# A change to a kernel

A Trainium2 kernel in raw Bass. Each change is traced through the code before it is run; then its result is given, and at the end why.

## The inputs

From the reference program:

~~~python
D_MODEL = 1024
BATCH = 1
SEQ = 1024
DEPTH = 1
DEC_BATCH = 1
DEC_SEQ = 256
PAST_LEN = 128
D_MIX = D_MODEL
HEAD_DIM = 64
D_ATTN = D_MIX // 2
N_HEADS = D_ATTN // HEAD_DIM
N_KV_HEADS = 2
Q_PER_KV = N_HEADS // N_KV_HEADS
D_KV = N_KV_HEADS * HEAD_DIM
D_CONV = D_MIX - D_ATTN
CONV_WIDTH = 31
CONV_PAD = CONV_WIDTH // 2
D_IN = D_ATTN + 2 * D_KV + 2 * D_CONV
N_EXPERTS = 16
CAPACITY_FACTOR = 2
D_EXPERT = D_MODEL
GRID_W = 64
ROPE_THETA = 10000.0
ROPE_AXIS_DIM = HEAD_DIM // 2
Q_BLOCK = 128
EPS = 1e-6
kernel_name = "hybrid_conformer_axialgqa_ec_moe_encoder"
_drawn_inputs = setup_inputs
def setup_inputs(seed: int = 0) -> dict:
    key = jax.random.key(seed)
    ks = jax.random.split(key, 24)
    f32 = jnp.float32
    nrm = lambda k, shape, sc: jax.random.normal(k, shape, f32) * sc
    D = D_MODEL
    return {
        "x_prompt": nrm(ks[0], (BATCH, SEQ, D), 1.0),
        "x_sample": nrm(ks[1], (DEC_BATCH, DEC_SEQ, D), 1.0),
        "c_prompt": nrm(ks[2], (BATCH, D), 1.0),
        "c_sample": nrm(ks[3], (DEC_BATCH, D), 1.0),
        "ada_w": nrm(ks[4], (DEPTH, D, 6 * D), 0.5 * D ** -0.5),
        "ada_b": nrm(ks[5], (DEPTH, 6 * D), 0.02),
        "norm_mix": 1.0 + nrm(ks[6], (DEPTH, D), 0.05),
        "w_in": nrm(ks[7], (DEPTH, D, D_IN), D ** -0.5),
        "q_norm": 1.0 + nrm(ks[8], (DEPTH, HEAD_DIM), 0.05),
        "k_norm": 1.0 + nrm(ks[9], (DEPTH, HEAD_DIM), 0.05),
        "conv_w": nrm(ks[10], (DEPTH, CONV_WIDTH, 1, D_CONV), CONV_WIDTH ** -0.5),
        "conv_b": nrm(ks[11], (DEPTH, D_CONV), 0.02),
        "conv_ln_g": 1.0 + nrm(ks[12], (DEPTH, D_CONV), 0.05),
        "conv_ln_b": nrm(ks[13], (DEPTH, D_CONV), 0.02),
        "w_out": nrm(ks[14], (DEPTH, D_MIX, D), D_MIX ** -0.5),
        "norm_ffn": 1.0 + nrm(ks[15], (DEPTH, D), 0.05),
        "w_router": nrm(ks[16], (DEPTH, D, N_EXPERTS), D ** -0.5),
        "w_gate": nrm(ks[17], (DEPTH, N_EXPERTS, D, D_EXPERT), D ** -0.5),
        "w_up": nrm(ks[18], (DEPTH, N_EXPERTS, D, D_EXPERT), D ** -0.5),
        "w_down": nrm(ks[19], (DEPTH, N_EXPERTS, D_EXPERT, D), D_EXPERT ** -0.5),
    }
def setup_inputs(seed=0):
    import zlib
    import numpy as np
    out = dict(_drawn_inputs(seed))
    spreads = {}
    factors = {'ada_b': 3.94,
     'norm_mix': 6.786,
     'q_norm': 8.0,
     'k_norm': 8.0,
     'conv_b': 8.0,
     'conv_ln_g': 7.046,
     'conv_ln_b': 8.0,
     'norm_ffn': 5.212}
    for name, (base, spread) in spreads.items():
        noise = np.random.default_rng([zlib.crc32(name.encode()), seed]).standard_normal(out[name].shape)
        drawn = base * np.exp(spread * noise) if base else spread * noise
        out[name] = __import__('jax').numpy.asarray(drawn.astype(out[name].dtype))
    for name, factor in factors.items():
        out[name] = (out[name] * factor).astype(out[name].dtype)
    return out
~~~

## The kernel

This version passes the check below. Parts that the changes do not touch are left out, as marked.

~~~python
from contextlib import ExitStack
import numpy as np
import concourse.bass as bass
from concourse import mybir
F32 = mybir.dt.float32
F32R = mybir.dt.float32r
U32 = mybir.dt.uint32
ACT = mybir.ActivationFunctionType
ALU = mybir.AluOpType
AX = mybir.AxisListType
P = 128
D = 1024
KC = D // P
SP_TOK, SS_TOK = 1024, 256
TOK = SP_TOK + SS_TOK
NT = TOK // P
NPAIR = NT // 2
HD = 64
NH = 8
NKV = 2
QPK = NH // NKV
DA = NH * HD
DKV = NKV * HD
DC = D - DA
CC = DC // P
TAPS = 31
# ... lines 27 to 35 left out
A_PROMPT = PAD
A_SAMPLE = PAD + SP_TOK + 2 * PAD
# ... lines 38 to 48 stand in the diff
ADA_SETS = ((SHIFT1, 4), (GATE1, 4), (SCALE2, 4))
ROW_C, ROW_NMIX, ROW_NFFN, ROW_CB, ROW_LG, ROW_LB, ROW_AB = 0, 16, 24, 32, 36, 40, 44
ROWS = ROW_AB + 48
def encoder_layer(nc, x_p, x_s, c_p, c_s, ada_w, ada_b, norm_mix, w_in, q_norm, k_norm, conv_w, conv_b,
# ... lines 53 to 58 left out
    Z1 = small + 16384
    Z2 = Z1 + 81920
    Z3 = Z2 + 93184
    at = {"small": small}
    def put(name, shape, dt, offset):
        return nc.alloc_sbuf_tensor_at(name, shape, dt, offset=offset)
# ... lines 65 to 71 left out
    ones = keep("ones", [P, P])
# ... lines 73 to 75 left out
    mod = keep("mod", [P, 6 * KC, 2])
    a1 = keep("a1", [P, KC, 2])
    a2 = keep("a2", [P, KC, 2])
    ss_x = keep("ss_x", [P, 2])
# ... lines 80 to 86 left out
    eps_col = keep("eps_col", [P, 1])
# ... lines 88 to 96 left out
    rope_c = put("rope_c", [P, 8, 2, HD], F32, at["small"])
    rope_s = put("rope_s", [P, 8, 2, HD], F32, at["small"] + 4096)
    gate1_row = put("gate1_row", [P, 2, D], F32, at["small"])
    assert at["small"] + 8192 <= Z1, at["small"] + 8192 - Z1
    x_in = put("x_in", [P, 2, D], F32, Z1)
    h_t = put("h_t", [P, 2, KC, 2 * P], F32, Z1 + 8192)
    w_in_sb = put("w_in_sb", [P, KC, D_IN], F32, Z1 + 24576)
    ada = [put(f"ada{k}", [P, 4 * ADA_BLOCK], F32, Z2 + 8192 * k if k < KC - 1 else Z1 + 8192) for k in range(KC)]
    rows = put("rows", [ROWS, P], F32, Z3)
# ... lines 106 to 127 stand in the diff
    mix_t = put("mix_t", [P, CC, TOK], F32, Z1 + 57344)
# ... lines 129 to 137 stand in the diff
    h2_t = put("h2_t", [P, KC, 2 * P], F32, Z2 + 65536)
    w_hi = put("w_hi", [P, KC, D], F32R, Z2)
# ... lines 140 to 146 stand in the diff
    LOW2 = 32
    RANKED = LOW2 + NE
    aff_h = put("aff_h", [P, HT, 3, NE], F32, Z2 + 87040)
    aff_r = put("aff_r", [P, SS_TOK // P, NE], F32, Z2 + 87808)
    aff_p = put("aff_p", [RANKED, HALF], F32, Z1 + 77824)
# ... lines 152 to 187 left out
    with ExitStack() as ctx:
        two = [ctx.enter_context(nc.psum_tensor(f"banks{2 * i}", [P, 2, 512], F32)) for i in range(4)]
        def bank(k):
            return two[k // 2][:, k % 2, :]
# ... lines 192 to 200 left out
        x_loaded = sem("x_loaded")
# ... lines 202 to 215 left out
        x_squared = sem("x_squared")
# ... lines 217 to 234 left out
        high_ready = sem("high_ready")
# ... lines 236 to 244 left out
        turn_bank_free = sem("turn_bank_free")
# ... lines 246 to 251 left out
        centred = sem("centred")
        squared = sem("squared")
        var_ready = sem("var_ready")
        root_ready = sem("root_ready")
        inv_ready = sem("inv_ready")
        scaled = sem("scaled")
        conv_out = sem("conv_out")
# ... lines 259 to 339 left out
                order(("x", p), 4)
        order(("q", NPAIR - 1, 0), 3)
# ... lines 342 to 347 stand in the diff
        def a_cols(p):
            return A_SAMPLE if group(p) else A_PROMPT + 2 * P * p
        def attention_phases():
            n = 0
            for t0, nt in ((0, SP_TOK // P), (SP_TOK // P, SS_TOK // P)):
# ... lines 353 to 364 left out
        def last_tile(i, l, first):
            j, t0, _, s0 = phases[i]
            if first:
# ... lines 368 to 378 stand in the diff
            for r, src, n in ((ROW_C, c_p[0], KC), (ROW_C + KC, c_s[0], KC), (ROW_NMIX, norm_mix[0], KC),
                              (ROW_NFFN, norm_ffn[0], KC), (ROW_CB, conv_b[0], CC), (ROW_LG, ln_g[0], CC),
                              (ROW_LB, ln_b[0], CC), (ROW_AB, ada_b[0], 6 * KC)):
                sp.dma_start(rows[r:r + n, :], src.rearrange("(k q) -> k q", q=P)).then_inc(rows_loaded, 16)
            sp.dma_start(taps_row[:, :], conv_w[0, :, 0, :]).then_inc(rows_loaded, 16)
            ada_view = ada_w[0].rearrange("(k q) n -> k q n", q=P)
            def ada_cols(s):
                c, n = ADA_SETS[s]
                return slice(P * c, P * c + ADA_BLOCK * n)
# ... lines 388 to 394 stand in the diff
                    sp.dma_start(sin_sb[:, :, :], rope_sin.rearrange("(t q) i -> q t i", q=P)).then_inc(gains_loaded, 16)
            w_view = w_in[0].rearrange("(k q) n -> q k n", q=P)
            sp.dma_start(w_in_sb[:, :, NQKV:], w_view[:, :, NQKV:]).then_inc(wu_loaded, 16)
            sp.dma_start(w_in_sb[:, :, 0:NQKV], w_view[:, :, 0:NQKV]).then_inc(wqkv_loaded, 16)
            for r, c in ((0, GATE1), (4, GATE2)):
                sp.dma_start(bias_rows[r:r + 4, :], ada_b[0, P * c:P * c + D].rearrange("(b n) -> b n", b=4)).then_inc(bias_rows_loaded, 16)
            sp.dma_start(router[:, :, :], w_router[0].rearrange("(k q) e -> q k e", q=P)).then_inc(router_loaded, 16)
# ... lines 402 to 408 stand in the diff
            for k in range(KC):
                if k == 2:
                    sp.wait_ge(qkv_ready, 2 * NT)
                sp.dma_start(ada2[k][:, :], ada_view[k, :, ada_cols(1)]).then_inc(ada_loaded[k // 2], 16)
            for k in range(KC):
                if k < KC - 1:
                    sp.wait_ge(ada_used, (KC - 1) + k + 1)
                else:
# ... lines 417 to 423 stand in the diff
            down_view = w_down[0].rearrange("e (k q) n -> e q k n", q=P)
            def load_gate_up(e, h, before=None):
                for i in range(KC // 2):
                    if before is not None:
                        sp.wait_ge(chunk_used, before + KC * h + 2 * i + 2)
                    pair = slice(2 * i, 2 * i + 2)
                    sp.dma_start(raw[h][:, pair, 0:D // 2], gate_view[e, h, :, pair, :]).then_inc(raw_loaded[2 * h + i // 2], 16)
                    sp.dma_start(raw[h][:, pair, D // 2:D], up_view[e, h, :, pair, :]).then_inc(raw_loaded[2 * h + i // 2], 16)
            def load_down(e, before=None):
                for i in range(KC // 2):
                    if before is not None:
                        sp.wait_ge(chunk_used, before + 2 * KC + 2 * i + 2)
                    pair = slice(2 * i, 2 * i + 2)
                    sp.dma_start(raw[2][:, pair, :], down_view[e, :, pair, :]).then_inc(raw_loaded[4 + i // 2], 16)
            for p in range(NPAIR):
                if p == 0:
                    sp.wait_ge(conv_out, 3 * CC)
                    sp.wait_ge(out_copied, STEPS + 1)
                else:
                    sp.wait_ge(x1_ready, 2 * p)
                sp.dma_start(x_again[:, :, :], x_rows(p)).then_inc(x_reloaded, 16)
                if p == NPAIR - 1:
                    sp.wait_ge(mix_ready, NT)
# ... lines 447 to 463 left out
        def _(pool):
            pool.memset(ident[:, :], 0.0).then_inc(ident_made, 1)
            pool.memset(ones[:, :], 1.0).then_inc(fills_made, 1)
            pool.memset(eps_col[:, :], EPS).then_inc(fills_made, 1)
# ... lines 468 to 471 left out
            pool.memset(a_t[:, :, 0:A_PROMPT], 0.0).then_inc(fills_made, 1)
            pool.memset(a_t[:, :, A_PROMPT + SP_TOK:A_SAMPLE], 0.0).then_inc(fills_made, 1)
            pool.memset(a_t[:, :, A_SAMPLE + SS_TOK:A_ROW], 0.0).then_inc(fills_made, 1)
# ... lines 475 to 484 left out
            pool.memset(v_one[:, :, :, HD:HD + 1], 1.0).then_inc(fills_made, 1)
            for q in range(NT):
# ... lines 487 to 489 left out
                    pool.wait_ge(rotated, q)
                pool.tensor_tensor(sq[:, :, :], qk[a][:, :, :], qk[a][:, :, :], ALU.mult).then_inc(sq_ready, 1)
# ... lines 492 to 498 stand in the diff
                        last = pool.tensor_tensor(out[:, h0:h0 + nh, :, b], even[:, h0:h0 + nh, :, 1 - b], t, ALU.mult)
                last.then_inc(rot2_ready, 1)
# ... lines 501 to 507 left out
            j0, t0, _, _ = phases[0]
# ... lines 509 to 522 left out
            for span in range(len(SPANS)):
                pool.wait_ge(conv_done[span], CC * TAPS)
# ... lines 525 to 545 left out
            def expert(e, more):
# ... lines 547 to 555 left out
                pool.indirect_dma_start(y_s_strips, bass.IndirectOffsetOnAxis(i_now[:, 3:4], axis=0), ye_s[:, :], None,
                                        compute_op=ALU.add).then_inc(scattered, 16)
                pool.wait_ge(y_p_ready, e + 2)
                pool.sem_inc(pool_steps, 1)
                pool.indirect_dma_start(y_p[0], bass.IndirectOffsetOnAxis(i_now[:, 2:3], axis=0), ye_p[:, :], None,
                                        compute_op=ALU.add).then_inc(scattered, 16)
# ... lines 562 to 567 left out
        def _(act):
# ... lines 569 to 581 left out
            def square_x(p):
                act.wait_ge(x_loaded, 16 * (p + 1))
# ... lines 584 to 592 stand in the diff
                n = turn_at["x", p] + i
                act.wait_ge(t_ready[n % 2], n // 2 + 1)
# ... lines 595 to 605 stand in the diff
                    src = bank(n % 2)[0:HD, :].rearrange("d (h q) -> d h q", h=4)
                    last = act.activation(q_st[0:HD, t, 4 * i:4 * i + 4, :], src, ACT.Copy)
                else:
                    src = bank(n % 2)[0:HD, 0:NKV * P].rearrange("d (j q) -> d j q", j=NKV)
                    act.activation(k_hi[0:HD, :, P * t:P * (t + 1)], src, ACT.Copy)
                    last = act.activation(k_hi[HD:P, :, P * t:P * (t + 1)], src, ACT.Copy)
                last.then_inc(high_ready, 1)
            def copies(p, a):
# ... lines 614 to 616 left out
                    act.wait_ge(t_ready[n % 2], n // 2 + 1)
                act.wait_ge(qkv_ready, 2 * q + 1)
# ... lines 619 to 625 stand in the diff
            def sigmoid(p, i):
# ... lines 627 to 630 left out
                act.activation(sig[:, n % 2, :], bank(2 + n % 2)[:, 256:512], ACT.Sigmoid).then_inc(sig_ready, 1)
# ... lines 632 to 661 left out
            def squares(s):
                for c in range(CC):
# ... lines 664 to 672 stand in the diff
                    act.activation(c_t[s][:, c, :], c_t[s][:, c, :], ACT.Silu, scale=cols[:, ROW_LG + c:ROW_LG + c + 1],
                                   bias=cols[:, ROW_LB + c:ROW_LB + c + 1]).then_inc(conv_out, 1)
# ... lines 675 to 686 stand in the diff
                act.activation(probs[:, h % 2, 0:P * nk], two[h % 2][:, :, :].rearrange("p b n -> p (b n)")[:, 0:P * nk], ACT.Exp,
                               bias=negmax[:, h:h + 1]).then_inc(probs_ready, 1)
# ... lines 689 to 700 left out
            def high_weights(k):
                act.wait_ge(w_out_loaded, 16)
                act.wait_ge(q_copied, SP_TOK // P * NKV * QPK)
                act.activation(w_hi[:, k, :], w_out_sb[:, k, :], ACT.Copy).then_inc(w_hi_ready, 1)
            def tile_high(q):
# ... lines 706 to 712 stand in the diff
            exponent(0, 0, phases[0][2])
            for i, (j, t0, nt, s0) in enumerate(phases):
                def soft(l, first, last):
                    n = (l + s0) * QPK
                    nxt_nk = nt if not last else phases[i + 1][2] if i + 1 < len(phases) else None
                    for h in range(QPK):
# ... lines 719 to 723 left out
                        if h == 2 and not (first and i == 0):
                            mix_out(*last_tile(i, l, first))
                if t0 == 0:
# ... lines 727 to 738 stand in the diff
                            high_weights(k)
                    if j == 1:
# ... lines 741 to 751 stand in the diff
                act.wait_ge(x1_ready, q + 1)
# ... lines 753 to 757 left out
                act.activation(xn2[:, a, :], x1[:, a, :], ACT.Square, accum_out=ss_x[:, 0:1]).then_inc(x1_squared, 1)
                act.wait_ge(x1_squared, q + 1)
                act.activation(rt_x[:, 0:1], ss_x[:, 0:1], ACT.Sqrt, scale=1.0 / D, bias=eps_col[:, :]).then_inc(x1_root, 1)
            def h2_out(p):
                if p:
                    act.wait_ge(logits_ready, p)
                for i in range(0, 4, 2):
                    n = 4 * p + i
                    act.wait_ge(t2_ready[n % 2], n // 2 + 1)
                    for c in range(2):
                        k = 2 * i + c
                        last = act.activation(h2_t[:, k, :], bank(4 + n % 2)[:, 256 * c:256 * (c + 1)], ACT.Identity,
                                              scale=a2[:, k, group(p):group(p) + 1],
                                              bias=mod[:, SHIFT2 + k, group(p):group(p) + 1])
# ... lines 772 to 796 left out
            def split_high(e, c):
                ph, k = c // KC, c % KC
                act.wait_ge(raw_loaded[c // 4], (32 if ph == 2 else 64) * (e + 1))
                act.wait_ge(chunk_used, STREAM * e + c + 1)
                act.activation(high[c % RING][:, :], raw[ph][:, k, :], ACT.Copy).then_inc(hi_ready, 1)
# ... lines 802 to 804 left out
            def silu_rows(e, h):
                act.wait_ge(chunk_used, RING + STREAM * e + KC * (h + 1))
                act.activation(hid[:, 512 * h:512 * h + 512], bank(2 * h), ACT.Silu).then_inc(sil_ready, 1)
# ... lines 808 to 813 left out
            def strips_x(e):
                act.wait_ge(xs_turned, e + 1)
                for k in range(KC):
                    last = act.activation(xs_t[:, k, :], bank(7)[:, CAP_S * k:CAP_S * (k + 1)], ACT.Identity,
                                          scale=a2[:, k, 1:2], bias=mod[:, SHIFT2 + k, 1:2])
# ... lines 819 to 822 left out
            act.wait_ge(mix_ready, NT)
# ... lines 824 to 835 left out
            def expert(e, more):
# ... lines 837 to 839 left out
                split_high(e, 14)
                split_high(e, 15)
                silu_rows(e, 0)
                split_high(e, 16)
                split_high(e, 17)
# ... lines 845 to 855 stand in the diff
                if more:
                    x_high(e + 1, 0)
                    x_high(e + 1, 1)
                    for c in range(3):
                        split_high(e + 1, c)
# ... lines 861 to 867 left out
        def _(pe):
# ... lines 869 to 875 left out
            def mod_step(s, k, w, loaded):
                if s == 0 and k == 0:
                    pe.wait_ge(silu_ready, 1)
                if s and k == 0:
                    pe.wait_ge(rows_copied, s)
                pe.wait_ge(ada_loaded[k // 2], 32 * loaded)
                for j in range(ADA_SETS[s][1]):
                    last = pe.matmul(bank(2)[STRIP * j:STRIP * (j + 1), :], silu_pad[:, k, :], w[:, ADA_BLOCK * j:ADA_BLOCK * (j + 1)],
                                     start=(k == 0), stop=(k == KC - 1))
                last.then_inc(rows_ready if k == KC - 1 else ada_used, 1)
# ... lines 886 to 972 left out
            pe.wait_ge(qkv_copied, 2 * NT)
# ... lines 974 to 985 stand in the diff
                pe.matmul(out, ident[:, row:row + 1].to_broadcast([P, m]), mod_rows[:, c:c + n], start=True, stop=False)
                for i in range(n // 256):
                    last = pe.matmul(out[:, 256 * i:256 * (i + 1)], ident[0:8, bias_row + i:bias_row + i + 1].to_broadcast([8, m]),
                                     bias_rows[:, :], start=False, stop=(i == n // 256 - 1))
                return last
            def gate_row(n):
                g, half = n // 2, n % 2
                if n >= 2:
# ... lines 994 to 1000 stand in the diff
            for n in range(4):
                gate_row(n)
            for k in range(KC):
                mod_step(2, k, ada2[k], 3)
            pe.wait_ge(mod_ready, 2)
# ... lines 1006 to 1016 stand in the diff
                    pe.wait_ge(probs_ready, n - 1)
                k0 = P * t0
                for c in range(0, P * nk, 512):
                    w = min(512, P * nk - c)
                    for part, ks in enumerate((k_hi, k_lo)):
# ... lines 1022 to 1051 left out
            j0, t00, nt0, _ = phases[0]
            scores(0, 0, j0, t00, nt0, first=True)
            scores(1, 1, j0, t00, nt0, first=True)
            for i, (j, t0, nt, s0) in enumerate(phases):
# ... lines 1056 to 1072 left out
                if t0 == 0:
                    steps_of(pe, nt, attend)
# ... lines 1075 to 1090 stand in the diff
                    pe.wait_ge(mix_gated, q - 1)
                attn, conv = tile_parts(mix_lo, c_lo, q)
# ... lines 1093 to 1189 left out
            def gate_up(e, h, k):
                chunk(e, KC * h + k, x_hi[:, k, :], x_lo[:, k, :], 2 * h)
# ... lines 1192 to 1235 left out
            def expert(e, more):
# ... lines 1237 to 1246 left out
                gate_up(e, 1, 2)
                gate_up(e, 1, 3)
                turn_strips(e)
# ... lines 1250 to 1259 stand in the diff
                    pe.wait_ge(xs_scaled, e + 2)
                turn_hid(e, 1)
# ... lines 1262 to 1283 left out
        def _(dve):
# ... lines 1285 to 1292 left out
            for g in range(2):
# ... lines 1294 to 1299 left out
                for b in range(2):
                    dve.tensor_tensor(out_c[:, :, :, b], cos_sb[:, :, :], over_tiles(gain[:, :, b]), ALU.mult).then_inc(tables_ready, 1)
                dve.tensor_tensor(out_s[:, :, :, 0], sin_sb[:, :, :], over_tiles(ngain[:, :, 1]), ALU.mult).then_inc(tables_ready, 1)
                dve.tensor_tensor(out_s[:, :, :, 1], sin_sb[:, :, :], over_tiles(gain[:, :, 0]), ALU.mult).then_inc(tables_ready, 1)
            def norm_x(p):
                dve.wait_ge(x_root, p + 1)
                dve.reciprocal(rs_x[:, :], rt_x[:, :]).then_inc(x_recip, 1)
                dve.wait_ge(x_recip, p + 1)
                for a in range(2):
                    dve.tensor_scalar(x_in[:, a, :], x_in[:, a, :], rs_x[:, a:a + 1], None, ALU.mult).then_inc(x_normed, 1)
# ... lines 1310 to 1312 left out
            def mod_cols(s, turned=7):
                c0, nb = ADA_SETS[s]
                for j in range(nb):
                    c = c0 + 4 * j
                    bias = cols[:, ROW_AB + c:ROW_AB + c + 4].unsqueeze(2).to_broadcast([P, 4, 2])
# ... lines 1318 to 1322 left out
            def scale_of(out, norm_row, scale_col):
                gain = cols[:, norm_row:norm_row + KC].unsqueeze(2).to_broadcast([P, KC, 2])
                dve.scalar_tensor_tensor(out=out[:, :, :], in0=mod[:, scale_col:scale_col + KC, :], scalar=1.0, in1=gain,
                                         op0=ALU.add, op1=ALU.mult).then_inc(scale_ready, 1)
# ... lines 1327 to 1333 stand in the diff
                    k = 2 * i + c
                    last = dve.tensor_scalar(h_t[:, (p + 1) % 2, k, :], bank(n % 2)[:, 256 * c:256 * (c + 1)], a1[:, k, g:g + 1],
# ... lines 1336 to 1344 stand in the diff
                                             q_st[0:HD, t, 4 * i:4 * i + 4, :].bitcast(F32), ALU.subtract)
                else:
                    src = bank(n % 2)[0:HD, 0:NKV * P].rearrange("d (j q) -> d j q", j=NKV)
                    for lo in (0, HD):
# ... lines 1349 to 1351 left out
            def qk_norm(q):
                a = q % 2
                dve.wait_ge(sq_ready, q + 1)
                dve.tensor_reduce(ss_q[:, a, :], sq[:, :, :], AX.X, ALU.add).then_inc(sq_summed, 1)
                dve.wait_ge(q_root, q + 1)
                dve.reciprocal(rs_q[:, a, :], rt_q[:, a, :]).then_inc(q_recip, 1)
                dve.wait_ge(q_recip, q + 1)
                dve.tensor_tensor(qk[a][:, :, :], qk[a][:, :, :], rs_q[:, a, :].unsqueeze(2).to_broadcast([P, 10, HD]),
# ... lines 1360 to 1366 stand in the diff
                dve.tensor_tensor(qk[a][:, :, :], rot1[:, :, :], rot2[:, :, :], ALU.add).then_inc(rotated, 1)
# ... lines 1368 to 1374 stand in the diff
                if isinstance(k, int) and k == 0:
                    dve.tensor_scalar(c_t[s][:, c, :], a_t[:, c, o:o + n], taps[:, c, 0:1], cols[:, ROW_CB + c:ROW_CB + c + 1],
                                      ALU.mult, ALU.add).then_inc(conv_done[s], 1)
                else:
                    dve.wait_ge(conv_done[s], k * CC + (c + 1 - CC))
                    dve.scalar_tensor_tensor(out=c_t[s][:, c, :], in0=a_t[:, c, bass.ds(k + o, n)], scalar=taps[:, c, bass.ds(k, 1)],
                                             in1=c_t[s][:, c, :], op0=ALU.mult, op1=ALU.add).then_inc(conv_done[s], 1)
            def some_taps(s, first, last):
# ... lines 1383 to 1399 stand in the diff
                if p:
                    low_out(p - 1, 0, 0)
# ... lines 1402 to 1426 left out
                for i in range(3):
                    low_out(NPAIR - 1, a, i)
# ... lines 1429 to 1456 stand in the diff
            scale_of(a2, ROW_NFFN, SCALE2)
            def maximum(n, h, nk):
# ... lines 1459 to 1470 left out
            def divide(step):
                dve.wait_ge(weighed, step * QPK + 2 * QPK)
                o = bank(6)[:, 0:QPK * (HD + 1)].rearrange("q (h d) -> q h d", h=QPK)
                dve.reciprocal(rsum[:, :, :], o[:, :, HD:HD + 1]).then_inc(sums_inverted, 1)
                dve.wait_ge(sums_inverted, step + 1)
# ... lines 1476 to 1502 stand in the diff
                    step_taps(0)
                    maximum(n + 3, 3, nt)
# ... lines 1505 to 1511 left out
                    steps_of(dve, nt, between)
                elif j == 0:
# ... lines 1514 to 1524 stand in the diff
                    low_weights(7)
                    between(1, False, True)
# ... lines 1527 to 1529 left out
            def gate_mix(q):
# ... lines 1531 to 1536 left out
                dve.tensor_tensor(x1[:, a, :], two[a][:, :, :].rearrange("p b n -> p (b n)"), gate1_row[:, g, :], ALU.mult).then_inc(mix_gated, 1)
            def norm_x1(q):
                a = q % 2
                dve.wait_ge(x1_root, q + 1)
                dve.reciprocal(rs_x[:, 0:1], rt_x[:, 0:1]).then_inc(x1_recip, 1)
                dve.wait_ge(x1_recip, q + 1)
                dve.tensor_scalar(xn2[:, a, :], x1[:, a, :], rs_x[:, 0:1], None, ALU.mult).then_inc(xn2_ready, 1)
            def h2_out(p):
# ... lines 1545 to 1547 left out
                for i in range(1, 4, 2):
                    n = 4 * p + i
                    dve.wait_ge(t2_ready[n % 2], n // 2 + 1)
                    for c in range(2):
                        k = 2 * i + c
# ... lines 1553 to 1559 stand in the diff
            gate_mix(0)
            tile_low(2)
# ... lines 1562 to 1574 left out
            def shift_logits(g, lg, v, m):
# ... lines 1576 to 1578 left out
                dve.tensor_tensor(v, lg, m.unsqueeze(len(m.shape)).to_broadcast(list(v.shape)), ALU.subtract).then_inc(router_shifted, 1)
            def affinities(g, v, m, inv):
                dve.wait_ge(router_exp, g + 1)
                dve.tensor_reduce(m, v, AX.X, ALU.add).then_inc(router_sum, 1)
                dve.wait_ge(router_sum, g + 1)
                dve.reciprocal(inv, m).then_inc(router_inv, 1)
                dve.wait_ge(router_inv, g + 1)
                dve.tensor_tensor(v, v, inv.unsqueeze(len(inv.shape)).to_broadcast(list(v.shape)), ALU.mult).then_inc(aff_ready, 1)
# ... lines 1587 to 1758 left out
~~~

## The check

Each version is built for the chip and then run in the instruction-level simulator with its race detector on. The run must end, and the outputs must be finite and agree with the reference within bounds. A version can fail by a data race, a semaphore race, a deadlock, NaN or inf, wrong values, a read of memory that it has not written, or a refusal by the build. The simulator fills memory that was never written with NaN and refuses most reads of bytes that still belong to an earlier tile.

## Change 1, to the kernel above

~~~diff
--- before.py
+++ after.py
@@ -38,11 +38,9 @@
 A_LEN = A_SAMPLE + SS_TOK + PAD
 A_ROW = A_LEN + 4
 C_SAMPLE = SP_TOK + 2 * PAD
-SPANS = ((0, SP_TOK // 2), (SP_TOK // 2, SP_TOK // 2), (C_SAMPLE, SS_TOK))
-SPAN = SP_TOK // 2
+FIRST = 3 * P
+SPANS = ((C_SAMPLE, SS_TOK), (0, FIRST), (FIRST, SP_TOK - FIRST))
 PROMPT_TILES = SP_TOK // P
-STEP_TAPS = 2
-assert STEP_TAPS * 2 * PROMPT_TILES >= TAPS
 SHIFT1, SCALE1, GATE1, SHIFT2, SCALE2, GATE2 = (i * KC for i in range(6))
 ADA_BLOCK = 512
 STRIP = 32
@@ -106,22 +104,23 @@
     taps_row = put("taps_row", [TAPS, DC], F32, Z3 + 512)
     gains = put("gains", [P, 2, HD], F32, Z3 + 2560)
     ngains = put("ngains", [P, 2, HD], F32, Z3 + 3072)
-    cos_sb = put("cos_sb", [P, 8, HD // 2], F32, Z1 + 16384)
-    sin_sb = put("sin_sb", [P, 8, HD // 2], F32, Z1 + 17408)
+    cos_sb = put("cos_sb", [P, 8, HD // 2], F32, Z3 + 4096)
+    sin_sb = put("sin_sb", [P, 8, HD // 2], F32, Z3 + 5120)
     q_st = put("q_st", [P, NT, NH, P], F32R, Z2)
     k_hi = put("k_hi", [P, NKV, TOK], F32R, Z2 + 40960)
     k_lo = put("k_lo", [P, NKV, TOK], F32R, Z2 + 51200)
     v_one = put("v_one", [P, NT, NKV, HD + 1], F32, Z2 + 61440)
     a_t = put("a_t", [P, CC, A_ROW], F32, Z2 + 71680)
-    junk = put("junk", [P, D], F32, Z3 + 4096)
-    qk = [put(f"qk{i}", [P, 10, HD], F32, Z3 + 8192 + 2560 * i) for i in range(2)]
-    sq = put("sq", [P, 10, HD], F32, Z3 + 13312)
+    junk = put("junk", [P, 2, 2, D], F32, Z1 + 8192)
+    qk = [put(f"qk{i}", [P, 10, HD], F32, Z3 + 10240 + 2560 * i) for i in range(2)]
+    sq = put("sq", [P, 10, HD], F32, Z3 + 15360)
     rot1 = sq
-    rot2 = put("rot2", [P, 10, HD], F32, Z3 + 15872)
-    sig = put("sig", [P, 2, 2 * P], F32, Z3 + 18432)
+    rot2 = put("rot2", [P, 10, HD], F32, Z3 + 17920)
+    sig = put("sig", [P, 2, 2 * P], F32, Z2 + 4096 * (SP_TOK // P - 2))
     ada2_at = [Z1, Z1 + 8192] + [Z1 + 32768 + 8192 * i for i in range(KC - 2)]
     ada2 = [put(f"ada2_{k}", [P, 4 * ADA_BLOCK], F32, ada2_at[k]) for k in range(KC)]
-    c_t = [put(f"c_t{i}", [P, CC, n], F32, Z3 + 8192 * i) for i, (_, n) in enumerate(SPANS)]
+    c_at = (Z3, Z3 + 4096, Z3 + 10240)
+    c_t = [put(f"c_t{i}", [P, CC, n], F32, c_at[i]) for i, (_, n) in enumerate(SPANS)]
     w_out_sb = put("w_out_sb", [P, KC, D], F32, Z1)
     probs = put("probs", [P, 2, SP_TOK], F32, Z1 + 32768)
     probs_t = put("probs_t", [P, KC, QPK, P], F32, Z1 + 40960)
@@ -129,9 +128,9 @@
     q_now = put("q_now", [P, 2, P], F32R, Z1 + 77824)
     out_rows = put("out_rows", [P, QPK, HD], F32, Z1 + 78848)
     rsum = put("rsum", [P, QPK, 1], F32, Z1 + 79872)
-    sq_c = [put(f"sq_c{i}", [P, CC, SPANS[i][1]], F32, o) for i, o in enumerate((Z1 + 16384, Z1 + 45056, Z2 + 88064))]
-    rt_c = [put(f"rt_c{i}", [P, SPANS[i][1]], F32, o) for i, o in enumerate((Z1 + 24576, Z1 + 53248, Z2 + 92160))]
-    rs_c = [put(f"rs_c{i}", [P, SPAN], F32, o) for i, o in enumerate((Z1 + 26624, Z1 + 55296))]
+    sq_c = [put(f"sq_c{i}", [P, CC, SPANS[i][1]], F32, o) for i, o in enumerate((Z1 + 16384, Z1 + 20480, Z1 + 40960))]
+    rt_c = [put(f"rt_c{i}", [P, SPANS[i][1]], F32, o) for i, o in enumerate((Z1 + 26624, Z1 + 27648, Z1 + 51200))]
+    rs_c = [put(f"rs_c{i}", [P, SPANS[i][1]], F32, o) for i, o in enumerate((Z1 + 29184, Z1 + 30208, Z1 + 53760))]
     x_again = put("x_again", [P, 2, D], F32, Z1 + 32768)
     x1 = put("x1", [P, 2, D], F32, Z1 + 40960)
     xn2 = put("xn2", [P, 2, D], F32, Z1 + 49152)
@@ -140,7 +139,7 @@
     w_lo = put("w_lo", [P, KC, D], F32R, Z1)
     s_hi = put("s_hi", [P, 2, KC, P], F32R, Z2 + 73728)
     mix_lo = put("mix_lo", [P, CC, TOK], F32R, Z1 + 57344)
-    c_lo = [put(f"c_lo{i}", [P, CC, n], F32R, Z3 + 8192 * i) for i, (_, n) in enumerate(SPANS)]
+    c_lo = [put(f"c_lo{i}", [P, CC, n], F32R, c_at[i]) for i, (_, n) in enumerate(SPANS)]
     logits_t = put("logits_t", [NE, TOK], F32, Z2 + 81920)
     HALF = SP_TOK // 2
     HT = HALF // P
@@ -342,6 +341,10 @@
         order(("q", NPAIR - 1, 1), 3)
         def group(p):
             return 1 if p == NPAIR - 1 else 0
+        def pair(p):
+            return (p + NPAIR - 1) % NPAIR
+        def tile(q):
+            return 2 * pair(q // 2) + q % 2
         def x_rows(p):
             src = x_s[0] if group(p) else x_p[0, 2 * P * p:2 * P * (p + 1), :]
             return src.rearrange("(a q) d -> q a d", q=P)
@@ -368,11 +371,11 @@
                 pj, pt0, pnt, _ = phases[i - 1]
                 return s0 - 1, pt0 + pnt - 1, pj
             return l + (s0 - 1), l + (t0 - 1), j
-        MEAN_BANK = (0, 1, 3)
-        VAR_BANK = (1, 1, 3)
+        STAT_BANK = (((3, 0, SS_TOK),), ((6, 0, FIRST),), ((1, 0, 512), (3, 512, SP_TOK - FIRST)))
         def tile_parts(t_mix, t_c, q):
-            o = P * (q % (SPAN // P))
-            return t_mix[:, :, P * q:P * (q + 1)], t_c[q // (SPAN // P)][:, :, o:o + P]
+            s = 0 if q >= PROMPT_TILES else 1 if q < FIRST // P else 2
+            o = P * (q - (PROMPT_TILES, 0, FIRST // P)[s])
+            return t_mix[:, :, P * q:P * (q + 1)], t_c[s][:, :, o:o + P]
         block = ctx.enter_context(nc.Block())
         @block.sync
         def _(sp):
@@ -388,7 +391,7 @@
             for k in range(KC):
                 sp.dma_start(ada[k][:, :], ada_view[k, :, ada_cols(0)]).then_inc(ada_loaded[k // 2], 16)
                 if k == 3:
-                    sp.dma_start(x_in[:, :, :], x_rows(0)).then_inc(x_loaded, 16)
+                    sp.dma_start(x_in[:, :, :], x_rows(pair(0))).then_inc(x_loaded, 16)
                     sp.dma_start(gains[:, 0, :], q_norm[0].partition_broadcast(P)).then_inc(gains_loaded, 16)
                     sp.dma_start(gains[:, 1, :], k_norm[0].partition_broadcast(P)).then_inc(gains_loaded, 16)
                     sp.dma_start(cos_sb[:, :, :], rope_cos.rearrange("(t q) i -> q t i", q=P)).then_inc(gains_loaded, 16)
@@ -402,7 +405,7 @@
             for p in range(1, NPAIR):
                 n = turn_at["x", p - 1] + 3
                 sp.wait_ge(t_ready[n % 2], n // 2 + 1)
-                sp.dma_start(x_in[:, :, :], x_rows(p)).then_inc(x_loaded, 16)
+                sp.dma_start(x_in[:, :, :], x_rows(pair(p))).then_inc(x_loaded, 16)
             n = turn_at["x", NPAIR - 1] + 3
             sp.wait_ge(t_ready[n % 2], n // 2 + 1)
             sp.wait_ge(qkv_ready, 2 * NT - 4)
@@ -417,7 +420,7 @@
                     sp.wait_ge(rows_ready, 2)
                 sp.dma_start(ada2[k][:, :], ada_view[k, :, ada_cols(2)]).then_inc(ada_loaded[k // 2], 16)
             sp.wait_ge(rows_ready, 3)
-            sp.wait_ge(scaled, CC)
+            sp.wait_ge(scaled, 2 * CC)
             sp.dma_start(w_out_sb[:, :, :], w_out[0].rearrange("(k q) n -> q k n", q=P)).then_inc(w_out_loaded, 16)
             gate_view = w_gate[0].rearrange("e (k q) (h n) -> e h q k n", q=P, h=2)
             up_view = w_up[0].rearrange("e (k q) (h n) -> e h q k n", q=P, h=2)
@@ -492,7 +495,7 @@
                 pool.wait_ge(q_normed, q + 1)
                 even = qk[a][:, :, :].rearrange("p h (i b) -> p h i b", b=2)
                 out = rot2[:, :, :].rearrange("p h (i b) -> p h i b", b=2)
-                tab = rope_s[:, q % 8, :, :].rearrange("p g (i b) -> p g i b", b=2)
+                tab = rope_s[:, tile(q) % 8, :, :].rearrange("p g (i b) -> p g i b", b=2)
                 for b in range(2):
                     for g, h0, nh in ((0, 0, NH), (1, NH, NKV)):
                         t = tab[:, g:g + 1, :, b].to_broadcast([P, nh, HD // 2])
@@ -584,9 +587,7 @@
                 if p:
                     act.wait_ge(x_recip, p)
                 for a in range(2):
-                    if p or a:
-                        act.wait_ge(x_squared, 2 * p + a)
-                    act.activation(junk[:, :], x_in[:, a, :], ACT.Square, accum_out=ss_x[:, a:a + 1]).then_inc(x_squared, 1)
+                    act.activation(junk[:, (p + 1) % 2, a, :], x_in[:, a, :], ACT.Square, accum_out=ss_x[:, a:a + 1]).then_inc(x_squared, 1)
                 act.wait_ge(x_squared, 2 * p + 2)
                 act.activation(rt_x[:, :], ss_x[:, :], ACT.Sqrt, scale=1.0 / D, bias=eps_col[:, :]).then_inc(x_root, 1)
             def x_out(p, i):
@@ -595,11 +596,11 @@
                 for c in range(2):
                     k = 2 * i + c
                     last = act.activation(h_t[:, (p + 1) % 2, k, :], bank(n % 2)[:, 256 * c:256 * (c + 1)], ACT.Identity,
-                                          scale=a1[:, k, group(p):group(p) + 1],
-                                          bias=mod[:, SHIFT1 + k, group(p):group(p) + 1])
+                                          scale=a1[:, k, group(pair(p)):group(pair(p)) + 1],
+                                          bias=mod[:, SHIFT1 + k, group(pair(p)):group(pair(p)) + 1])
                 last.then_inc(t_free[n % 2], 1)
             def high_out(p, a, i):
-                t = 2 * p + a
+                t = tile(2 * p + a)
                 n = turn_at["q", p, a] + i
                 act.wait_ge(t_ready[n % 2], n // 2 + 1)
                 if i < 2:
@@ -619,7 +620,7 @@
                 act.activation(qk[a][:, 0:NH, :], bank(4 + a).rearrange("p (h d) -> p h d", h=NH), ACT.Copy).then_inc(qkv_copied, 1)
                 act.wait_ge(qkv_ready, 2 * q + 2)
                 act.activation(qk[a][:, NH:NH + NKV, :], bank(6 + a)[:, 0:DKV].rearrange("p (h d) -> p h d", h=NKV), ACT.Copy)
-                act.activation(v_one[:, q, :, 0:HD], bank(6 + a)[:, DKV:2 * DKV].rearrange("p (h d) -> p h d", h=NKV),
+                act.activation(v_one[:, tile(q), :, 0:HD], bank(6 + a)[:, DKV:2 * DKV].rearrange("p (h d) -> p h d", h=NKV),
                                ACT.Copy).then_inc(qkv_copied, 1)
                 act.wait_ge(sq_summed, q + 1)
                 act.activation(rt_q[:, a, :], ss_q[:, a, :], ACT.Sqrt, scale=1.0 / HD, bias=eps_col[:, :]).then_inc(q_root, 1)
@@ -664,9 +665,10 @@
                     act.wait_ge(centred, CC * s + c + 1)
                     act.activation(sq_c[s][:, c, :], c_t[s][:, c, :], ACT.Square).then_inc(squared, 1)
             def root(s):
-                n = SPANS[s][1]
                 act.wait_ge(var_ready, s + 1)
-                act.activation(rt_c[s][:, :], bank(VAR_BANK[s])[:, 0:n], ACT.Sqrt, scale=1.0 / DC, bias=eps_col[:, :]).then_inc(root_ready, 1)
+                for b, c0, c1 in STAT_BANK[s]:
+                    last = act.activation(rt_c[s][:, c0:c1], bank(b)[:, 0:c1 - c0], ACT.Sqrt, scale=1.0 / DC, bias=eps_col[:, :])
+                last.then_inc(root_ready, 1)
             def silu_span(s):
                 for c in range(CC):
                     act.wait_ge(scaled, CC * s + c + 1)
@@ -675,12 +677,14 @@
             def gate_row_out(n):
                 act.wait_ge(gate_rows_ready, n + 1)
                 act.activation(gate1_row[:, n // 2, 512 * (n % 2):512 * (n % 2) + 512], bank(4 + n % 2), ACT.Copy).then_inc(gate_rows_copied, 1)
+            squares(0)
+            squares(1)
+            root(0)
+            root(1)
             copy_rows(1)
             for n in range(4):
                 gate_row_out(n)
             copy_rows(2)
-            squares(0)
-            root(0)
             act.sem_inc(turn_bank_free, 2)
             def exponent(n, h, nk):
                 act.wait_ge(max_ready, n + 1)
@@ -706,7 +710,7 @@
                 if q >= 2:
                     act.wait_ge(mix_ready, q - 1)
                 act.wait_ge(out_copied, (phases[1][3] + q if q < PROMPT_TILES else phases[3][3] + q - PROMPT_TILES) + 2)
-                act.wait_ge(conv_out, CC * (q // (SPAN // P) + 1))
+                act.wait_ge(conv_out, CC * (1 if q >= PROMPT_TILES else 2 if q < FIRST // P else 3))
                 attn, conv = tile_parts(mix_t, c_t, q)
                 act.activation(s_hi[:, q % 2, 0:CC, :], attn, ACT.Copy)
                 act.activation(s_hi[:, q % 2, CC:KC, :], conv, ACT.Copy).then_inc(s_hi_ready, 1)
@@ -727,12 +731,11 @@
                     steps_of(act, nt, soft)
                     if j == 0:
                         silu_span(0)
+                        silu_span(1)
                 else:
                     soft(0, True, False)
                     for k in range(3 if j == 0 else 2):
                         high_weights(6 * j + k)
-                    if j == 1:
-                        squares(2)
                     soft(1, False, True)
                     if j == 0:
                         for k in range(3, 6):
@@ -741,11 +744,9 @@
                         tile_high(0)
                         tile_high(1)
                     if j == 0:
-                        squares(1)
+                        squares(2)
             mix_out(*last_tile(len(phases) - 1, phases[-1][2], False))
-            root(1)
             root(2)
-            silu_span(1)
             silu_span(2)
             def norm2(q):
                 a = q % 2
@@ -845,11 +846,12 @@
                 hid_high(e, 0)
                 split_high(e, 18)
                 strips_hid(e)
-                for c in range(19, 22):
-                    split_high(e, c)
-                silu_rows(e, 1)
+                split_high(e, 19)
+                split_high(e, 20)
                 if more:
                     strips_x(e + 1)
+                split_high(e, 21)
+                silu_rows(e, 1)
                 split_high(e, 22)
                 hid_high(e, 1)
                 split_high(e, 23)
@@ -974,12 +976,14 @@
             def mean(s):
                 for c in range(CC):
                     pe.wait_ge(conv_done[s], CC * (TAPS - 1) + c + 1)
-                    last = pe.matmul(bank(MEAN_BANK[s])[:, 0:SPANS[s][1]], ones[:, :], c_t[s][:, c, :], start=(c == 0), stop=(c == CC - 1))
+                    for b, c0, c1 in STAT_BANK[s]:
+                        last = pe.matmul(bank(b)[:, 0:c1 - c0], ones[:, :], c_t[s][:, c, c0:c1], start=(c == 0), stop=(c == CC - 1))
                 last.then_inc(mean_ready, 1)
             def variance(s):
                 pe.wait_ge(squared, CC * (s + 1))
                 for c in range(CC):
-                    last = pe.matmul(bank(VAR_BANK[s])[:, 0:SPANS[s][1]], ones[:, :], sq_c[s][:, c, :], start=(c == 0), stop=(c == CC - 1))
+                    for b, c0, c1 in STAT_BANK[s]:
+                        last = pe.matmul(bank(b)[:, 0:c1 - c0], ones[:, :], sq_c[s][:, c, c0:c1], start=(c == 0), stop=(c == CC - 1))
                 last.then_inc(var_ready, 1)
             def mod_row(out, row, bias_row, c, n):
                 m = out.shape[0]
@@ -994,7 +998,17 @@
                     pe.wait_ge(gate_rows_copied, n - 1)
                 mod_row(bank(4 + n % 2), STRIP * half + g, 2 * half, 0, 512).then_inc(gate_rows_ready, 1)
             last_turn = n_turns[0] - 1
-            for k in range(KC):
+            mean(0)
+            mod_step(1, 0, ada2[0], 2)
+            mod_step(1, 1, ada2[1], 2)
+            mean(1)
+            for k in range(2, 4):
+                mod_step(1, k, ada2[k], 2)
+            variance(0)
+            for k in range(4, 6):
+                mod_step(1, k, ada2[k], 2)
+            variance(1)
+            for k in range(6, KC):
                 mod_step(1, k, ada2[k], 2)
             mod_turn(1, 7)
             pe.wait_ge(bias_rows_loaded, 32)
@@ -1006,11 +1020,8 @@
             mod_turn(2, 7)
             for n in (last_turn - 1, last_turn):
                 pe.wait_ge(t_free[n % 2], n // 2 + 1)
-            mean(0)
-            variance(0)
             pe.wait_ge(gate_rows_copied, 4)
-            pe.wait_ge(centred, CC)
-            pe.wait_ge(root_ready, 1)
+            pe.wait_ge(root_ready, 2)
             def scores(n, h, j, t0, nk, first=False):
                 pe.wait_ge(q_copied, n + 1)
                 if not first:
@@ -1075,16 +1086,14 @@
                 elif j == 0:
                     attend(0, True, False)
                     pe.wait_ge(probs_ready, s0 * QPK)
-                    mean(1)
+                    mean(2)
                     attend(1, False, True)
-                    mean(2)
                 else:
                     attend(0, True, False)
-                    variance(1)
+                    variance(2)
                     attend(1, False, True)
             weigh(HEADS_ALL - 1, STEPS - 1, QPK - 1, *phases[-1][0:3])
             turn_out(STEPS - 1)
-            variance(2)
             pe.wait_ge(probs_ready, HEADS_ALL)
             def project_out(q, half):
                 if q >= 2:
@@ -1250,10 +1259,11 @@
                 gate_up(e, 1, 4)
                 pe.wait_ge(hs_copied, e + 1)
                 strips(e, 2)
-                for k in range(5, KC):
-                    gate_up(e, 1, k)
+                gate_up(e, 1, 5)
                 if more:
                     turn_xs(e + 1)
+                gate_up(e, 1, 6)
+                gate_up(e, 1, 7)
                 pe.wait_ge(y_p_ready, e + 1)
                 down(e, 0)
                 if more:
@@ -1327,7 +1337,7 @@
             scale_of(a1, ROW_NMIX, SCALE1)
             dve.wait_ge(scale_ready, 1)
             def x_out(p, i):
-                g = group(p)
+                g = group(pair(p))
                 n = turn_at["x", p] + i
                 dve.wait_ge(t_ready[n % 2], n // 2 + 1)
                 for c in range(2):
@@ -1336,9 +1346,9 @@
                                              mod[:, SHIFT1 + k, g:g + 1], ALU.mult, ALU.add)
                 last.then_inc(t_free[n % 2], 1)
             def low_out(p, a, i):
-                t = 2 * p + a
+                t = tile(2 * p + a)
                 n = turn_at["q", p, a] + i
-                dve.wait_ge(high_ready, 3 * t + i + 1)
+                dve.wait_ge(high_ready, 3 * (2 * p + a) + i + 1)
                 if i < 2:
                     src = bank(n % 2)[0:HD, :].rearrange("d (h q) -> d h q", h=4)
                     last = dve.tensor_tensor(q_st[HD:P, t, 4 * i:4 * i + 4, :], src,
@@ -1360,7 +1370,7 @@
                                   ALU.mult).then_inc(q_normed, 1)
                 dve.wait_ge(q_normed, q + 1)
                 for g, h0, nh in ((0, 0, NH), (1, NH, NKV)):
-                    tab = rope_c[:, q % 8, g:g + 1, :].to_broadcast([P, nh, HD])
+                    tab = rope_c[:, tile(q) % 8, g:g + 1, :].to_broadcast([P, nh, HD])
                     dve.tensor_tensor(rot1[:, h0:h0 + nh, :], qk[a][:, h0:h0 + nh, :], tab, ALU.mult).then_inc(rot1_ready, 1)
                 dve.wait_ge(rot1_ready, 2 * q + 2)
                 dve.wait_ge(rot2_ready, q + 1)
@@ -1368,7 +1378,7 @@
             def gate_u(p, i):
                 n = CC * p + i
                 dve.wait_ge(sig_ready, n + 1)
-                dve.tensor_tensor(a_t[:, i, a_cols(p):a_cols(p) + 2 * P], bank(2 + n % 2)[:, 0:256], sig[:, n % 2, :],
+                dve.tensor_tensor(a_t[:, i, a_cols(pair(p)):a_cols(pair(p)) + 2 * P], bank(2 + n % 2)[:, 0:256], sig[:, n % 2, :],
                                   ALU.mult).then_inc(u_gated, 1)
             def tap(s, c, k):
                 o, n = SPANS[s]
@@ -1383,17 +1393,19 @@
                 for i in range(first, last):
                     tap(s, i % CC, i // CC)
             BESIDE = 40
+            S_TAPS, A_TAPS = ((0, 0), (0, 70), (70, 124), (124, 124), (124, 124)), ((0, 0), (0, 0), (0, 12), (12, 68), (68, 124))
             def beside(p, first, last):
-                if p >= NPAIR - 2:
-                    o = BESIDE * (p - NPAIR + 2)
-                    some_taps(0, o + first, o + last)
+                if p:
+                    todo = [(0, i) for i in range(*S_TAPS[p])] + [(1, i) for i in range(*A_TAPS[p])]
+                    n = len(todo)
+                    for s, i in todo[n * first // BESIDE:n * last // BESIDE]:
+                        tap(s, i % CC, i // CC)
             x_out(0, 1)
             x_out(0, 3)
             for p in range(NPAIR):
                 if p + 1 < NPAIR:
                     norm_x(p + 1)
-                if p == NPAIR - 2:
-                    dve.wait_ge(x_squared, NT)
+                if p == 1:
                     dve.wait_ge(fills_made, 6)
                 gate_u(p, 0)
                 beside(p, 0, 4)
@@ -1429,28 +1441,31 @@
             def centre(s):
                 dve.wait_ge(mean_ready, s + 1)
                 for c in range(CC):
-                    dve.scalar_tensor_tensor(out=c_t[s][:, c, :], in0=bank(MEAN_BANK[s])[:, 0:SPANS[s][1]], scalar=-1.0 / DC,
-                                             in1=c_t[s][:, c, :], op0=ALU.mult, op1=ALU.add).then_inc(centred, 1)
+                    for b, c0, c1 in STAT_BANK[s]:
+                        last = dve.scalar_tensor_tensor(out=c_t[s][:, c, c0:c1], in0=bank(b)[:, 0:c1 - c0], scalar=-1.0 / DC,
+                                                        in1=c_t[s][:, c, c0:c1], op0=ALU.mult, op1=ALU.add)
+                    last.then_inc(centred, 1)
             def scale_span(s):
-                n = SPANS[s][1]
                 dve.wait_ge(root_ready, s + 1)
-                if s == 2:
-                    dve.wait_ge(scaled, CC * s)
-                rs = rs_c[min(s, 1)]
-                dve.reciprocal(rs[:, 0:n], rt_c[s][:, :]).then_inc(inv_ready, 1)
+                dve.reciprocal(rs_c[s][:, :], rt_c[s][:, :]).then_inc(inv_ready, 1)
                 dve.wait_ge(inv_ready, s + 1)
                 dve.wait_ge(squared, CC * (s + 1))
                 for c in range(CC):
-                    dve.tensor_tensor(c_t[s][:, c, :], c_t[s][:, c, :], rs[:, 0:n], ALU.mult).then_inc(scaled, 1)
+                    dve.tensor_tensor(c_t[s][:, c, :], c_t[s][:, c, :], rs_c[s][:, :], ALU.mult).then_inc(scaled, 1)
             dve.wait_ge(u_gated, CC * NPAIR)
             dve.wait_ge(rotated, NT)
             n = n_turns[0] - 1
             dve.wait_ge(t_ready[n % 2], n // 2 + 1)
-            some_taps(0, 2 * BESIDE, 100)
+            AHEAD = 7
+            centre(0)
+            some_taps(2, 0, 2 * CC)
+            centre(1)
+            scale_span(0)
+            some_taps(2, 2 * CC, 5 * CC)
             dve.wait_ge(rows_turned, 2)
             mod_cols(1)
-            some_taps(0, 100, CC * TAPS)
-            centre(0)
+            scale_span(1)
+            some_taps(2, 5 * CC, AHEAD * CC)
             dve.wait_ge(rows_turned, 3)
             mod_cols(2)
             dve.wait_ge(mod_ready, 3)
@@ -1476,27 +1491,33 @@
                 dve.tensor_tensor(out_rows[:, :, :], o[:, :, 0:HD], rsum[:, :, :].to_broadcast([P, QPK, HD]), ALU.mult).then_inc(out_divided, 1)
             maximum(0, 0, phases[0][2])
             maximum(1, 1, phases[0][2])
-            scale_span(0)
             for i, (j, t0, nt, s0) in enumerate(phases):
                 def between(l, first, last):
                     n = (l + s0) * QPK
                     nxt_nk = nt if not last else phases[i + 1][2] if i + 1 < len(phases) else None
-                    def chunks(s, k):
-                        for c in range(CC):
-                            tap(s, c, k)
+                    def chunks(k, c0, c1):
+                        for c in range(c0, c1):
+                            tap(2, c, k)
                     def step_taps(m):
                         if t0:
                             return
-                        k = STEP_TAPS * l + STEP_TAPS * PROMPT_TILES * j
-                        full = not (last and j == NKV - 1)
-                        if m == 0:
-                            chunks(1, k)
-                        elif m == 1:
-                            chunks(2, k)
-                            if full:
-                                chunks(2, k + 1)
-                        elif full:
-                            chunks(1, k + 1)
+                        if j == 0:
+                            k = 2 * l + AHEAD
+                            if m == 0:
+                                chunks(k, 0, 3)
+                            elif m == 1:
+                                chunks(k, 3, 4)
+                                chunks(k + 1, 0, 2)
+                            else:
+                                chunks(k + 1, 2, 4)
+                        else:
+                            k = l + (AHEAD + 2 * PROMPT_TILES)
+                            if m == 0:
+                                chunks(k, 0, 2)
+                            elif m == 1:
+                                chunks(k, 2, 3)
+                            else:
+                                chunks(k, 3, 4)
                     maximum(n + 2, 2, nt)
                     if not (first and i == 0):
                         divide(l + (s0 - 1))
@@ -1514,11 +1535,10 @@
                     between(0, True, False)
                     for k in range(3):
                         low_weights(k)
-                    centre(1)
+                    centre(2)
                     between(1, False, True)
                     for k in range(3, 6):
                         low_weights(k)
-                    centre(2)
                 else:
                     between(0, True, False)
                     low_weights(6)
@@ -1553,7 +1573,6 @@
                         last = dve.tensor_scalar(h2_t[:, k, :], bank(4 + n % 2)[:, 256 * c:256 * (c + 1)], a2[:, k, g:g + 1],
                                                  mod[:, SHIFT2 + k, g:g + 1], ALU.mult, ALU.add)
                     last.then_inc(t2_free[n % 2], 1)
-            scale_span(1)
             scale_span(2)
             dve.wait_ge(gate_rows_copied, 4)
             dve.wait_ge(scale_ready, 2)
~~~

### Trace

1. The diff in order:
   - `SPANS` becomes sample (256), prompt 0..383 and prompt 384..1023. `STEP_TAPS` goes.
   - SBUF: `cos_sb`, `sin_sb`, `junk`, `qk`, `sq`, `rot2`, `sig`, `c_t`, `sq_c`, `rt_c`, `rs_c` and `c_lo` move or change size.
   - `pair`/`tile` make the sample pair first; DMA, rope, `v_one`, `q_st`, `a1` and `a_t` indices follow.
   - `STAT_BANK`: span 0 bank 3, span 1 bank 6, span 2 banks 1 and 3.
   - The `w_out_sb` load waits `scaled` 8 instead of 4.
   - `square_x` loses its in-pair wait.
   - ACT: `squares(0)`, `squares(1)` and both roots run early; `squares(2)` stands at the end of the j=0 sample phase.
   - PE: means and variances are interleaved with `mod_step(1, ...)`; `variance(2)` stands in the j=1 sample phase. Expert steps are reordered on ACT and PE.
   - DVE: new tap schedule; `centre` and `scale_span` move.

2. Is the reordered pair index consistent? `pair(p)` for p=0..4 gives 4,0,1,2,3, and `tile(q)` gives 8,9,0,1,...,7. Parity is kept, so `qk[a]` matches. `rope_c[:, tile(q) % 8]` gives 0,1 for the sample tiles. `low_out` waits `high_ready` at 3*(2p+a)+i+1, a running count in issue order, which is right because `t` is no longer that order. This closes.

3. Z3 in bytes. `c_t[0]`: 4*256*4 = 4096 at 0..4096. `c_t[1]`: 6144 at 4096..10240. `c_t[2]`: 10240 at 10240..20480. `cos_sb`/`sin_sb` sit in 4096..6144, are read by DVE for the tables, and are overwritten by DVE taps from p=2. `qk`, `sq` and `rot2` fill 10240..20480; span 2 taps follow `dve.wait_ge(rotated, NT)` and the last `t_ready`, so those readers are done. The top is 20480, the old top. This closes.

4. Does `junk` damage `h_t`? `junk` is 16384 bytes at Z1+8192, exactly `h_t`, and its half (p+1)%2 is the half that `x_out(p)` fills later. The chain `x_squared`, `x_root`, `x_normed`, `t_ready` puts the square before the fill. Whether the PE reads of pair p-2 from that half are finished at `square_x(p)` depends on the call site among omitted lines. It remains open. The two `a` writes are disjoint, so the dropped wait inside a pair is not needed.

5. `sig` at Z2+24576 takes 2048 bytes of `q_st` tile 6. Tile 6 is written at p=4, a=0, after all other tiles but 7. That write needs `rotated` from DVE, and whether it follows the last `gate_u` on DVE is in omitted lines. Earlier tiles do not touch these bytes.

6. Do taps run before their input? Span 0 needs the sample pair gated at p=0; its taps are 0..69 at p=1 and 70..123 at p=2. Span 1 reads tokens up to 398, so it needs pairs gated at p=1 and p=2. At p=2 the list holds 54+12 = 66 entries, and span 1 entries begin at 54, near beside position 33 of 40. `gate_u(2, 3)` should stand earlier, in omitted lines. Totals are 70+54 = 124 and 12+56+56 = 124, which equal CC*TAPS. Span 2: 7 taps ahead, 16 in j=0 (k=7..22), 8 in j=1 (k=23..30), total 31. This closes for counts.

7. Early statistics. `mean(0)` uses bank 3, `mean(1)` bank 6 after `qkv_copied` 20; `variance` waits `squared`, which follows `centred`, so the centring reads of the bank come first. Is there a cycle? ACT does `squares(0)`, `squares(1)`, both roots, then `copy_rows(1)`. PE reaches `variance(1)` before finishing `mod_step(1)`, and DVE reaches `centre(1)` before `rows_turned` 2. No engine waits backward. `sq_c[0]`, `sq_c[1]`, `rt_c` and `rs_c` for spans 0 and 1 cover Z1+16384..31744, clear of `ada2` (Z1..16384 and from Z1+32768), and `w_out_sb` waits `scaled` 8. This closes.

8. Late statistics. `sq_c[2]` is 4*640*4 = 10240 bytes at Z1+40960..51200, written in `squares(2)`. What else lives there? `probs_t = put("probs_t", [P, KC, QPK, P], F32, Z1 + 40960)`: 16384 bytes, key tile k at Z1+40960+2048*k. The phases are prompt j=0, prompt j=1, sample j=0, sample j=1: `tile_high` indexes `phases[1][3] + q` for prompt tiles and `phases[3][3]` for sample tiles. Sample phases use two key tiles; as local tiles 0 and 1 they occupy Z1+40960..45056. The old `sq_c[1]`, written at this same point, began at Z1+45056, the first byte after them.

9. Is the buffer dead at `squares(2)`? ACT issues it at `if j == 0: squares(2)`, after `soft(1, False, True)`, so before the sample j=1 phase. PE still has that phase to do: `attend(0, True, False)`, `variance(2)`, `attend(1, False, True)`, then `weigh(HEADS_ALL - 1, STEPS - 1, ...)`. The attends and the last `weigh` need transposed probabilities for their heads. With k=0,1 they land in Z1+40960..45056, the bytes of `sq_c[2]` chunk 0 (40960..43520) and most of chunk 1 (43520..46080).

10. Does some wait separate them? `squares` waits only `centred` at CC*s+c+1, which orders it after `centre(2)`, not after PE's weighing of the last sample j=0 heads. `variance(2)` waits only `squared` 12. During `attend(0)` of j=1, probabilities are placed in `probs_t` before `variance(2)` reads `sq_c[2]`, and after or beside the squares. Thus either the squares overwrite live probabilities or probabilities overwrite squares, and nothing printed orders the pair. The copy and `weigh` lines are omitted, so local indices 0 and 1 rest on the shape (KC=8 cannot hold global tiles 8 and 9) and on the old offset.

11. Banks for span 2: `mean(2)` and `variance(2)` write banks 1 and 3. Sample scores need 256 columns, so `two[h % 2][:, :, :].rearrange(...)[:, 0:256]` stays in banks 0 and 2. Two waits protect the reuse: `centred` before the squares, and `squared` before the variance. This closes.

12. Expert section: `strips_x(e + 1)` moves before `split_high(e, 21)` and `silu_rows(e, 1)`, and PE moves `turn_xs(e + 1)` before `gate_up(e, 1, 6)`. `strips_x` waits `xs_turned`, raised after `gate_up(e, 1, 5)`, which needs chunk 13 only. No cycle shows.

13. Ranking: the overlap of `sq_c[2]` with the sample tiles of `probs_t` is met first and holds on the plain schedule; the openings of steps 4 and 5 are only possible. If every access happened to be ordered, the simulator would likely refuse a read of bytes that belong to the other buffer, and on a chip the result would be wrong values. With cross-engine accesses guarded only by `centred` and `squared`, the race detector is expected to report the shared bytes first.

Verdict before the run: it fails with a data race (chance of passing: 22 in 100).

### Result

The version failed with a data race.

~~~text
RaceCondition: Single-core race (core 0)
WRITE(sq_c2_126) without proper synchronization with prior op READ(probs_t_119) which is PE instruction #2172, but this WRITE is only synchronized with PE instructions through #2169.
Prior Instruction I-3982 :  PE Matmult wait:S[turn_bank_free]>=144 out=[dt.float32@banks6_set+130:[[1024, 128], [1, 65]]] in=[dt.float32@v_one_98_set+1040:[[1300, 128], [1, 65]], dt.float32@probs_t_119_set+256:[[4096, 128], [1, 128]]] start_tensor_calc=True stop_tensor_calc=False tile_size=(128, 128) tile_position=(0, 0) 
Current Instruction I-1540 : ACT Activation wait:S[centred]>=9 out=[dt.float32@sq_c2_126_set:[[2560, 128], [1, 640]]] in=[dt.float32@c_t2_116_set:[[2560, 128], [1, 640]], 0, 1, 0] func=ActivationFunctionType.Square  update:S[squared]++1
~~~

## Trying a fix

Steps 8 to 10 found it: `sq_c2` is sq_c[2], written after `centred` 9. The PE read of `probs_t` at element 256 is local key tile 0, head 2. ACT is ordered only through PE #2169, not #2172. Starting at Z1+45056 clears both sample key tiles.

~~~diff
--- before.py
+++ after.py
@@ -129,5 +129,5 @@
     out_rows = put("out_rows", [P, QPK, HD], F32, Z1 + 78848)
     rsum = put("rsum", [P, QPK, 1], F32, Z1 + 79872)
-    sq_c = [put(f"sq_c{i}", [P, CC, SPANS[i][1]], F32, o) for i, o in enumerate((Z1 + 16384, Z1 + 20480, Z1 + 40960))]
+    sq_c = [put(f"sq_c{i}", [P, CC, SPANS[i][1]], F32, o) for i, o in enumerate((Z1 + 16384, Z1 + 20480, Z1 + 45056))]
     rt_c = [put(f"rt_c{i}", [P, SPANS[i][1]], F32, o) for i, o in enumerate((Z1 + 26624, Z1 + 27648, Z1 + 51200))]
     rs_c = [put(f"rs_c{i}", [P, SPANS[i][1]], F32, o) for i, o in enumerate((Z1 + 29184, Z1 + 30208, Z1 + 53760))]
~~~

The squares now fill Z1+45056..55296, beyond the 4096 bytes of live sample probabilities and below `mix_t`. They overlap `rt_c[2]` and part of `rs_c[2]`, but `root(2)` waits `var_ready` 3, after the last PE read, and the reciprocal waits `root_ready` 3. No count changes. The remaining risk is a later fault hidden by this race, in the projection banks or the reordered expert steps; a pass is more likely than not. Chance of passing: 77 in 100.

The patched version passed the check.

The run confirms that the one-line move clears the race and that no second fault stops the check; it was not run on a chip. The patch cures the fault: the squares leave the live bytes, no wait is added, and the early statistics, spans and expert order all stay. Nothing of the change is given up. `rt_c[2]` and part of `rs_c[2]` now share bytes with `sq_c[2]`, but are written only after its last reader. That the live probabilities end with key tile 1, at Z1+45056, rests on left-out lines: the message shows tile 0 alone, and the passing run bears out the rest.

## Why change 1 failed

A wait covers only what is ordered before the increments that it counts: `centred` follows `mean(2)`, which stands before `attend(1, False, True)` and the sample weighing in it. The waits that ACT passes earlier, in `soft(1, False, True)`, do not cover PE #2172 either, as the message shows. Before the change, `sq_c[1]` at this place began past both sample key tiles, so their addresses, not a wait, kept them apart.

A chip could be harmed too (not run): the Trainium skill's architecture page says engines run in parallel and synchronise only through semaphores, so a matmul could read squares as probabilities.

The trace in hindsight. The forecast was right. Steps 8 to 10 decided it, and their finding on the shared start and the wait of `squares` holds.

Step 10 admitted that local indices 0 and 1 were inferred, since the copy and `weigh` lines are left out; the message confirms index 0. Its account of probabilities landing during `attend(0)` also rests on unseen lines and was not reported. Step 13's wrong values were not seen.

Steps 4 and 5 left `junk` against `h_t` and `sig` against `q_st` open. The patched version keeps both and passes, which settles them for the simulator only.

To carry over. When a scratch buffer is moved or enlarged inside another buffer's range, compute which sub-tiles are live at the new writer's place in the schedule. Either keep the new buffer off their bytes, or check that the new writer is ordered after their last reader. Check also that the next write of the old buffer on shared bytes is ordered after the scratch buffer's last reader.
